# A change to a kernel

A Trainium2 kernel in raw Bass. Each change is traced through the code before it is run; then its result is given, and at the end why.

## The inputs

From the reference program:

~~~python
D_MODEL = 1024
BATCH = 1
SEQ = 512
DEPTH = 2
CHUNK = 64
N_MIXERS = 4
RMS_EPS = 1e-6
A_HEADS = 16
A_HEAD_DIM = D_MODEL // A_HEADS
A_WIDTH = A_HEADS * A_HEAD_DIM
A_LEFT_CHUNKS = 8
A_BAND = (A_LEFT_CHUNKS + 1) * CHUNK
A_MAX_REL = 256
A_REL_SIZE = (CHUNK - 1) + A_MAX_REL + 1
SG_FF = 6 * D_MODEL
SG_HALF = SG_FF // 2
SG_GROUPS = 8
SG_WINDOW = 128
GLA_HEADS = 4
GLA_KEY_WIDTH = D_MODEL // 2
GLA_VALUE_WIDTH = D_MODEL
GLA_DK = GLA_KEY_WIDTH // GLA_HEADS
GLA_DV = GLA_VALUE_WIDTH // GLA_HEADS
GLA_GATE_RANK = 16
GLA_TAU = 16.0
GLA_IN_WIDTH = 2 * GLA_KEY_WIDTH + 2 * GLA_VALUE_WIDTH + GLA_GATE_RANK
SB_HEADS = 16
SB_HEAD_DIM = D_MODEL // SB_HEADS
SB_WIDTH = SB_HEADS * SB_HEAD_DIM
SB_BLOCK = 128
FFN_HIDDEN = 4 * D_MODEL
DEPTH_2 = 1
ATTN_WIDTH = 512
N_HEADS = 8
HEAD_DIM = 64
N_KV_GROUPS = 2
HEADS_PER_GROUP = N_HEADS // N_KV_GROUPS
KV_WIDTH = N_KV_GROUPS * HEAD_DIM
CMP_LEN = 32
CMP_STRIDE = 16
CMP_HIDDEN = 256
SEL_BLOCK = 64
SEL_TOPN = 16
def setup_inputs(seed=0):
    out = dict(first_inputs(seed))
    for name, value in second_inputs(seed + 1).items():
        if name != "x":
            out[name + "_2"] = value
    return out
def setup_inputs(seed=0):
    import zlib
    import numpy as np
    out = dict(_drawn_inputs(seed))
    spreads = {}
    factors = {'norm_mix': 3.529,
     'a_q_gain': 8.0,
     'a_k_gain': 8.0,
     'a_rel_bias': 3.118,
     'b_v_gain': 6.637,
     'b_b_s': 5.618,
     'b_ada_2': 8.0,
     'norm_g_2': 8.0,
     'q_norm_g_2': 8.0,
     'k_cmp_norm_g_2': 21.679,
     'k_slc_norm_g_2': 8.0,
     'k_win_norm_g_2': 8.0,
     'cmp_pos_k_2': 8.0,
     'cmp_pos_v_2': 8.0,
     'cmp_w1_k_2': 6.278,
     'cmp_w2_k_2': 6.613,
     'ssm_a_re_2': 64.0,
     'ssm_a_im_2': 64.0,
     'ssm_log_dt_2': 64.0,
     'ssm_b_re_2': 64.0,
     'ssm_b_im_2': 64.0,
     'ssm_c_re_2': 64.0,
     'ssm_c_im_2': 64.0,
     'glu_w_2': 3.521,
     'glu_b_2': 200.0}
    for name, (base, spread) in spreads.items():
        noise = np.random.default_rng([zlib.crc32(name.encode()), seed]).standard_normal(out[name].shape)
        drawn = base * np.exp(spread * noise) if base else spread * noise
        out[name] = __import__('jax').numpy.asarray(drawn.astype(out[name].dtype))
    for name, factor in factors.items():
        out[name] = (out[name] * factor).astype(out[name].dtype)
    return out
~~~

## The kernel

This version passes the check below. Parts that the changes do not touch are left out, as marked.

~~~python
import concourse.bass as bass
from concourse import mybir
from concourse.alu_op_type import AluOpType as ALU
from contextlib import ExitStack
import math
F32 = mybir.dt.float32
F32R = mybir.dt.float32r
ACT = mybir.ActivationFunctionType
AX = mybir.AxisListType
P = 128
T = 512
D = 1024
KT = D // P
TT = T // P
# ... lines 15 to 18 left out
N_AOUT = 4
# ... lines 20 to 22 left out
QUARTERS = 4
CHUNKS = 3
# ... lines 25 to 39 left out
S_HOUT = S_HGLU + 1
N_SLABS = S_HOUT + 4
# ... lines 42 to 47 stand in the diff
CMP_N, CMP_PAD = 31, 32
G_ALL, CH, ST, L = 32, 16, 64, 8
NCH = T // L
GB = 8
# ... lines 52 to 54 left out
def program(nc, I, out):
    ctx = ExitStack()
    with ctx:
        sems = {}
        def sem(name):
            if name not in sems:
                sems[name] = ctx.enter_context(nc.semaphore(name))
            return sems[name]
        def sb(name, shape, dt=F32):
            return ctx.enter_context(nc.sbuf_tensor(name, shape, dt))
        ARENA = nc.sbuf_base + 31 & ~31
        placed = [0]
        def at(name, offset, shape, dt=F32):
            size = 4 * math.prod(shape[1:])
            assert ARENA + offset + size <= nc.sbuf_usable_end, (name, offset, size)
            return nc.alloc_sbuf_tensor_at(name, shape, dt, offset=ARENA + offset)
        def seq(name, shape, dt=F32):
            o = placed[0]
            placed[0] += 4 * math.prod(shape[1:]) + 31 & ~31
            return at(name, o, shape, dt)
        K = 1024
        placed[0] = 109 * K
        xT = seq("xT", [P, KT, T])
# ... lines 78 to 84 left out
        mod_s = seq("mod_s", [P, 16])
        norm_g = seq("norm_g", [P, 5, KT])
        mod_a = seq("mod_a", [P, KT])
        ident = seq("ident", [P, P])
        ones = seq("ones", [P, P])
        eps = seq("eps", [P, 1])
        rstd = seq("rstd", [P, 32])
# ... lines 92 to 120 stand in the diff
        b_ws = at("b_ws", 80 * K, [P, SG_GROUPS, P])
        b_bs = at("b_bs", 84 * K, [P, SG_GROUPS, P])
# ... lines 123 to 126 left out
        uT = at("uT", 16 * K, [P, 4, T])
        hq = at("hq", 24 * K, [P, 4, T])
# ... lines 129 to 138 stand in the diff
        h_kn = at("h_kn", 64 * K, [P, TT, 256])
        h_kr = at("h_kr", 68 * K, [P, TT, 256])
# ... lines 141 to 150 left out
        h_flag = seq("h_flag", [P, TT])
# ... lines 152 to 178 left out
        U = at("U", 24 * K, [NCH, G_ALL, L * CH])
        UT = at("UT", 40 * K, [P, G_ALL, NCH])
# ... lines 181 to 210 left out
        ps = [ctx.enter_context(nc.psum_tensor(f"ps{b}", [P, 512], F32)) for b in range(8)]
        block = ctx.enter_context(nc.Block())
        class Count:
# ... lines 214 to 218 left out
            def add(self, name, n=1):
                self.at[name] = self.at.get(name, 0) + n
                return self(name)
            def base(self, name):
                return self.at.get(name, 0)
            def loop(self, eng, turns, turn):
                self.turn, before = turn, dict(self.at)
                with eng.Fori(0, turns) as reg:
                    self.reg = reg
                    yield reg
                for name, n in self.at.items():
                    assert n - before.get(name, 0) == turn.get(name, 0), (name, n - before.get(name, 0), turn.get(name, 0))
                    self.at[name] = before.get(name, 0) + turns * turn.get(name, 0)
                self.reg, self.turn = None, {}
        def ps_of(c):
            return ps[c.base("bank") % 8]
        def wait(eng, name, value):
            if not isinstance(value, int) or value > 0:
                eng.wait_ge(sem(name), value)
        A_WALK = [("p", 0), ("p", 1), ("x", 0), ("p", 2), ("x", 1), ("p", 3), ("x", 2), ("v", 0), ("x", 3), ("v", 1)]
        UNITS_A = [(h, it) for h in range(A_HEADS) for it in range(TT)]
        UNITS_H = [(i, g, it, br) for i in range(4) for g in range(H_GROUPS) for it in range(TT) for br in range(N_BR)]
        NUA, NUH = len(UNITS_A), len(UNITS_H)
        @block.sync
# ... lines 243 to 248 stand in the diff
                for s in range(2):
                    sp.wait_ge(sem("lo_done"), i * 2 + (s - 1))
                    sp.dma_start(w_raw[:, s, :], I["slabs"][i * 2 + s]).then_inc(sem(f"raw_in{s}"), 16)
            for m in range(KT):
                sp.wait_ge(sem("x_final"), m + 1)
                sp.dma_start(out[:, m, :], xT[:, m, :]).then_inc(sem("stored"), 16)
            sp.wait_ge(sem("stored"), 16 * KT)
        @block.gpsimd
        def _(gp):
            for s in range(2):
                gp.dma_start(cond[:, s, :], I["c"][s:s + 1, :].to_broadcast([P, D])).then_inc(sem("c_in"), 16)
            gp.memset(ones[:], 1.0).then_inc(sem("ones_set"), 1)
# ... lines 261 to 270 stand in the diff
                    gp.wait_ge(sem("s_done"), TT * (h - 2))
                gp.dma_start(a_bias[:, h % 3, :], I["a_bias"][h]).then_inc(sem(f"bias_in{h % 3}"), 16)
                ada(16 + 2 * h, 18 + 2 * h)
            with gp.Fori(0, ADA_TILES // 2) as i:
                for s in range(2):
                    gp.wait_ge(sem("ada_used"), i * 2 + (ADA_TILES + s - 1))
                    gp.dma_start(ada_raw[:, s, :], I["ada"][i * 2 + (ADA_TILES + s)]).then_inc(sem(f"ada_in{s}"), 16)
# ... lines 278 to 282 left out
                    gp.wait_ge(sem("ada_used"), i * 2 + (2 * ADA_TILES + s - 1))
                    gp.dma_start(ada_raw[:, s, :], I["ada"][i * 2 + (2 * ADA_TILES + s)]).then_inc(sem(f"ada_in{s}"), 16)
            gp.wait_ge(sem("ada_used"), N_ADA)
# ... lines 286 to 301 left out
        def _(pe):
            c = Count()
            mm = nc.tensor.matmul
            def bank(full=False):
                wait(pe, "acc_free", c("bank", -7))
                b = ps_of(c)
                c.add("bank")
                return b
            def three(o, w, x, start, stop, weights_move=False):
                for n, (a, b) in enumerate(((0, 0), (0, 1), (1, 0))):
                    l, r = (x[a], w[b]) if weights_move else (w[a], x[b])
                    last = mm(o, l, r, start=start and n == 0, stop=stop and n == 2)
                return last
            def slab_t(x, nk=KT, tiles=2, ready=None, first=True, final=True, after=None, banks=None, n=T):
                s = c.base("slab") % 2
                wait(pe, "lo_done", c("slab", 1))
                for m in range(tiles):
                    b = banks[m] if banks else bank()
# ... lines 320 to 325 stand in the diff
                    last.then_inc(sem("slab_used" if m == tiles - 1 else "acc_full"), 1)
                    if after:
                        after(m)
                if ready:
                    c.add(ready[1], nk)
                c.add("slab")
            def tile_of(hi, lo):
                return (lambda k: hi[:, k, :]), (lambda k: lo[:, k, :])
            H = tile_of(h_hi, h_lo)
            def panel_natural():
                bs = [bank() for _ in range(TT)]
                for half in range(2):
                    s = c.base("slab") % 2
                    wait(pe, "lo_done", c("slab", 1))
                    for t in range(TT):
# ... lines 341 to 346 stand in the diff
                            last.then_inc(sem("slab_used"), 1)
# ... lines 348 to 366 stand in the diff
                    w = a.shape[0]
# ... lines 368 to 413 stand in the diff
                else:
                    pe.wait_ge(sem("qn_done"), p + 1)
                    for b in range(4):
                        transposes([a_qn[:, p % 2, t, b * P:(b + 1) * P] for t in range(TT)], "xp_full")
            pe.wait_ge(sem("acc_free"), c("bank"))
            def score_a(u):
                h, it = u
                r = slice(HD * (h % 2), HD * (h % 2) + HD)
                return a_qT[r, h // 2, it * P:(it + 1) * P], a_kT[r, h // 2, 0:P * (it + 1)], P * (it + 1)
            attention(UNITS_A, score_a, lambda u, j: a_v[:, j, u[0] * HD:(u[0] + 1) * HD], "")
            pe.wait_ge(sem("o_done"), NUA)
# ... lines 425 to 435 stand in the diff
            for ch in range(CHUNKS):
                for s in range(4):
                    def mix(m):
                        gm = KT * ch + 2 * s + m
                        if gm == 0:
                            pe.wait_ge(sem("bv_scaled"), TT)
                        b = bank()
                        for t in range(TT):
# ... lines 444 to 454 stand in the diff
            b = bank()
            for t in range(TT):
                for k in range(KT):
                    last = three(b[:, t * 24:(t + 1) * 24], (wg_hi[:, k, :], wg_lo[:, k, :]),
                                 (h_hi[:, k, t * P:(t + 1) * P], h_lo[:, k, t * P:(t + 1) * P]), k == 0, k == KT - 1, weights_move=True)
            last.then_inc(sem("gates_full"), 1)
# ... lines 461 to 478 left out
            for kind in range(2):
                for g in range(H_GROUPS):
                    for m in range(2):
                        col = (kind * 2 + g) * HD
                        last = mm(b[0:CMP_PAD, col:col + HD], hdn[:, kind, m, g * CMP_PAD:(g + 1) * CMP_PAD], w2c[:, kind, m, :],
# ... lines 484 to 487 left out
            pe.wait_ge(sem("acc_free"), c("bank"))
            def score_h(u):
                i, g, it, br = u
# ... lines 491 to 494 left out
            def value_h(u, j):
                i, g, it, br = u
# ... lines 497 to 509 left out
            for blk in range(NBLK):
# ... lines 511 to 514 left out
                for q in range(2):
                    b = bank()
                    for g in range(4):
                        last = mm(b[0:CH, g * P:(g + 1) * P], bbo[:, 4 * q + g, :], Hc[:, 4 * q + g, 0:L * CH], start=True, stop=True)
                    last.then_inc(sem("kt_full"), 1)
                pe.wait_ge(sem("gt_done"), 2 * (blk + 1))
                for q in range(2):
                    b = bank()
                    for g in range(GB):
                        last = mm(b[:, g * NCH:(g + 1) * NCH], Gt[:, g, q * P:(q + 1) * P], UT[:, blk * GB + g, :], start=True, stop=True)
# ... lines 525 to 528 left out
                for g in range(GB):
# ... lines 530 to 532 left out
                    last = mm(o1, Hs[:, g, CH:], t_b[:, g, 0:NCH - 1], start=False, stop=True)
# ... lines 534 to 547 left out
        def _(act):
            c = Count()
            A = nc.scalar.activation
            def split():
                n = c.base("split")
                if c.reg is None and n >= N_SLABS:
                    return
                s = n % 2
                act.wait_ge(sem(f"raw_in{s}"), (c("split", -s) if c.reg is None else c("split", -s)) * 8 + 16)
                wait(act, "slab_used", c("split", -1))
                A(w_hi[s][:], w_raw[:, s, :], ACT.Copy).then_inc(sem("hi_done"), 1)
                c.add("split")
            def full(m, tiles=2):
                if m == tiles - 1:
                    act.wait_ge(sem("slab_used"), c("slab", 1))
                else:
                    act.wait_ge(sem("acc_full"), c.add("full"))
                b = ps_of(c)
                c.add("bank")
                return b
            def skip_t(tiles=2):
                split()
                c.add("full", tiles - 1)
                c.add("bank", tiles)
                c.add("slab")
            def natural(use):
                split()
                c.add("slab")
                split()
# ... lines 577 to 589 stand in the diff
                        act.wait_ge(sem("npre"), (KT - 1) * (n - 1) + k + 1)
                    else:
                        act.wait_ge(sem("acc_free"), c("bank"))
                    A(h_hi[:, k, :], pre[:, k, :], ACT.Identity, bias=mod[:, shift + k:shift + k + 1]).then_inc(sem("nhi"), 1)
# ... lines 594 to 634 stand in the diff
            act.wait_ge(sem("c_in"), 32)
            for s in range(2):
# ... lines 637 to 650 stand in the diff
                    natural(None)
                else:
                    c.add("bank", 4)
            attention(UNITS_A, lambda u: P * (u[1] + 1), "")
            for i in range(KT):
# ... lines 656 to 663 stand in the diff
            for p in range(6):
                natural(lambda t, b: A(b_v[:, t, p * 512:(p + 1) * 512], b[:], ACT.Gelu).then_inc(sem("bv_done"), 1))
            act.wait_ge(sem("v_red"), 1)
            A(stat[:, 0:TT], stat[:, 0:TT], ACT.Sqrt, bias=eps[:], scale=1.0 / SG_HALF).then_inc(sem("v_std"), 1)
            for ch in range(CHUNKS):
                for s in range(4):
                    split()
                    for m in range(2):
                        b = full(m)
                        wait(act, "acc_free", c("bank", -1))
                        A(b_u[:], b[:], ACT.Gelu).then_inc(sem("bu_done"), 1)
                        c.add("bank")
# ... lines 676 to 683 stand in the diff
            def square_q(t, b):
                A(h_sq[:, t, :], b[:], ACT.Square).then_inc(sem("h_sq_done"), 1)
            natural(square_q)
            act.wait_ge(sem("h_red"), 1)
            A(rstd[:], stat[:], ACT.Sqrt, bias=eps[:], scale=1.0 / HD).then_inc(sem("h_std"), 1)
            act.wait_ge(sem("hq_done"), 1)
            def square_k(t, b):
                A(h_t1[:, t, :, :], b[:, 0:256].rearrange("p (a b) -> p a b", b=32), ACT.Square).then_inc(sem("h_sq_done"), 1)
# ... lines 692 to 737 left out
                    act.wait_ge(sem("acc_free"), c("bank", -2))
# ... lines 739 to 745 left out
        def _(dve):
            c = Count()
            V = nc.vector
            tt, ts_, stt, cp = V.tensor_tensor, V.tensor_scalar, V.scalar_tensor_tensor, V.tensor_copy
            def step(ins, *more):
                for i in (ins, *more):
                    i.then_inc(sem("dve_step"), 1)
                    c.add("step")
                dve.wait_ge(sem("dve_step"), c("step"))
            def split():
                n = c.base("split")
                if c.reg is None and n >= N_SLABS:
                    return
                s = n % 2
                dve.wait_ge(sem("hi_done"), c("split", 1))
                tt(w_lo[s][:], w_raw[:, s, :], w_hi[s][:].bitcast(F32), ALU.subtract).then_inc(sem("lo_done"), 1)
                c.add("split")
            def full(m, tiles=2):
                if m == tiles - 1:
                    dve.wait_ge(sem("slab_used"), c("slab", 1))
                else:
                    dve.wait_ge(sem("acc_full"), c.add("full"))
                b = ps_of(c)
                c.add("bank")
                return b
            def free(ins, n=1):
                ins.then_inc(sem("acc_free"), n)
# ... lines 773 to 794 stand in the diff
            def natural(use):
                split()
                c.add("slab")
                split()
# ... lines 799 to 809 stand in the diff
                    ts_(diag[:, t, :], ident[:], rstd[:, t:t + 1], None, ALU.mult).then_inc(sem("ndiag"), 1)
                dve.wait_ge(sem("nbc"), n)
                b = ps_of(c)
                c.add("bank")
                for k in range(KT):
                    ins = stt(pre[:, k, :], xT[:, k, :], mod_a[:, k:k + 1], b[:], ALU.mult, ALU.mult)
                    if k < KT - 1:
                        ins.then_inc(sem("npre"), 1)
                    else:
                        free(ins)
                for k in range(KT):
# ... lines 821 to 847 stand in the diff
                            o = 2 * s + m
                            b = full(m)
                            dve.wait_ge(sem("relu_done"), c("hid", o + 1))
                            if o >= 2:
                                dve.wait_ge(sem("hid_lo_done"), c("hid", o - 1))
                            free(stt(relu2[:, o % 2, :], b[:], 0.0, relu[:, o % 2, :], ALU.max, ALU.mult))
# ... lines 854 to 863 stand in the diff
            dve.wait_ge(sem("consts_in"), 96)
            dve.wait_ge(sem("ones_set"), 2)
# ... lines 866 to 871 stand in the diff
                    banks = {}
                    natural(lambda t, b: banks.setdefault(t, b))
                    dve.wait_ge(sem("a_sq_done"), TT * (p + 1))
                    V.tensor_reduce(stat[:], a_sq[:].rearrange("p t (h d) -> p (t h) d", d=HD), AX.X, ALU.add).then_inc(sem("a_red"), 1)
# ... lines 876 to 890 left out
            def mask_a(u):
                h, it = u
                if it == 0:
                    dve.wait_ge(sem(f"bias_in{h % 3}"), 16 * (h // 3 + 1))
                return a_bias[:, h % 3, P * (TT - 1 - it):T]
# ... lines 896 to 904 stand in the diff
                tt(h_lo[:, i, :], ps_of(c)[:], h_hi[:, i, :].bitcast(F32), ALU.subtract).then_inc(sem("xo_lo"), 1)
# ... lines 906 to 912 stand in the diff
            dve.wait_ge(sem("bws_in"), 32)
            V.memset(b_ws[HD:P, :, 0:HD], 0.0).then_inc(sem("bws_masked"), 1)
            for p in range(6):
                def sq(t, b):
                    dve.wait_ge(sem("bv_done"), TT * p + t + 1)
                    v = b_v[:, t, p * 512:(p + 1) * 512]
                    free(V.tensor_tensor_reduce(out=b[:], in0=v, in1=v, scale=1.0, scalar=0.0, op0=ALU.mult, op1=ALU.add,
                                                accum_out=vss[:, t, p:p + 1]))
# ... lines 921 to 927 left out
            for ch in range(CHUNKS):
                for s in range(4):
                    split()
                    for m in range(2):
# ... lines 932 to 936 left out
                        if gm:
                            dve.wait_ge(sem("g_lo_done"), gm)
                        stt(b_vm[:].rearrange("p (n i) -> p n i", i=P), b[:].rearrange("p (n i) -> p n i", i=P), bv_g[:, gm:gm + 1],
# ... lines 940 to 942 left out
                        free(tt(b_vm[:], b_vm[:], b_u[:], ALU.mult), 2)
# ... lines 944 to 950 stand in the diff
            N_SMALL = 17
            banks = {}
            natural(lambda t, b: banks.setdefault(t, b))
            dve.wait_ge(sem("h_sq_done"), TT)
            V.tensor_reduce(stat[:], h_sq[:].rearrange("p t (h d) -> p (t h) d", d=HD), AX.X, ALU.add).then_inc(sem("h_red"), 1)
# ... lines 956 to 1062 left out
            def mask_h(u):
                i, g, it, br = u
                return h_cmask[:, it, :] if br == 0 else h_mask[:, P * (TT - 1 - it):T]
            def combine_h(u, unit):
# ... lines 1067 to 1076 stand in the diff
                    dve.wait_ge(sem("ho_done"), u)
                    ins = stt(o, p_, w, o, ALU.mult, ALU.add)
                ins.then_inc(sem("ho_done"), 1)
            attention(UNITS_H, lambda u: CMP_PAD if u[3] == 0 else P * (u[2] + 1), mask_h, combine_h, "h")
# ... lines 1081 to 1090 left out
            p_ = {k: v[:] for k, v in par.items()}
# ... lines 1092 to 1275 left out
def kernel(**inputs):
# ... lines 1277 to 1281 left out
    def natural(w):
        K, N = w.shape
        return w.reshape(K // 512, 4, 128, N // 512, 512).transpose(3, 0, 2, 1, 4).reshape(-1, 128, SLAB)
    def transposed(w):
        K, N = w.shape
# ... lines 1287 to 1289 left out
    def ffn(l):
        up = np.split(transposed(a["ffn_w1"][l]), QUARTERS)
        return [x for pair in zip(up, down(a["ffn_w2"][l], QUARTERS)) for x in pair]
# ... lines 1293 to 1309 left out
    col = lambda v: v.reshape(-1, 128).T
    ada = lambda m: m.T.reshape(-1, 128, D)
    A = {"slabs": slabs, "ada": np.concatenate([ada(a["ada_w"][0]), ada(a["ada_w"][1]), ada(a["w_ada_2"][0])]),
         "xT": a["x"][0].T.reshape(KT, 128, T).transpose(1, 0, 2), "ident": np.eye(128),
         "norm_g": np.stack([col(a["norm_mix"][0]), col(a["norm_ffn"][0]), col(a["norm_mix"][1]), col(a["norm_ffn"][1]),
                             col(a["norm_g_2"][0])], 1),
         "mod_b": np.concatenate([col(a["ada_b"][0]), col(a["ada_b"][1]), col(a["b_ada_2"][0])], 1),
         "aqk_g": np.stack([np.tile(a["a_q_gain"][0], 2), np.tile(a["a_k_gain"][0], 2)], 1),
         "bv_g": col(a["b_v_gain"][0]), "c": np.concatenate([a["c"], a["c_2"]])}
    p, y = np.arange(128)[:, None], np.arange(T)[None, :]
    bias = a["a_rel_bias"][0][:, np.clip(p - y + 384, -63, 256) + 63]
# ... lines 1321 to 1325 left out
    tiles = lambda m: m.reshape(TT, 128, -1).transpose(1, 0, 2)
    A["h_cmask"] = tiles(np.where(np.arange(CMP_PAD)[None, :] * 16 + 31 <= t[:, None], 0.0, -BIG))
    A["h_cmask"][:, :, CMP_N] = -BIG
    A["h_flag"] = tiles((t >= 31)[:, None])[:, :, 0]
# ... lines 1330 to 1355 left out
    arrays, I = {}, {}
# ... lines 1357 to 1359 left out
        I[name] = nc.dram_tensor(f"in_{name}", v.shape, F32, kind="ExternalInput").ap()
# ... lines 1361 to 1365 left out
~~~

## The check

Each version is built for the chip and then run in the instruction-level simulator with its race detector on. The run must end, and the outputs must be finite and agree with the reference within bounds. A version can fail by a data race, a semaphore race, a deadlock, NaN or inf, wrong values, a read of memory that it has not written, or a refusal by the build. The simulator fills memory that was never written with NaN and refuses most reads of bytes that still belong to an earlier tile.

## Change 1, to the kernel above

~~~diff
--- before.py
+++ after.py
@@ -42,6 +42,7 @@
 ADA_TILES = 48
 ADA2_TILES = 24
 N_ADA = 2 * ADA_TILES + ADA2_TILES
+ADA_FIRST = 12
 A_HEADS, HD = 16, 64
 SG_HALF, SG_GROUPS = 3072, 8
 H_HEADS, H_GROUPS, N_BR = 8, 2, 3
@@ -92,29 +93,30 @@
         stat = seq("stat", [P, 32])
         aqk_g = seq("aqk_g", [P, 2])
         bv_g = seq("bv_g", [P, SG_HALF // P])
-        neg_max = seq("neg_max", [P, 4])
-        row_sum = seq("row_sum", [P, 4])
-        row_inv = seq("row_inv", [P, 4])
+        neg_max = seq("neg_max", [P, 8])
+        row_sum = seq("row_sum", [P, 8])
+        row_inv = seq("row_inv", [P, 8])
         vss = seq("vss", [P, TT, 6])
         ada_raw = at("ada_raw", 93 * K, [P, 2, D])
         cond = at("cond", 101 * K, [P, 2, D])
-        sq_x = at("sq_x", 0, [P, KT, T])
+        ada_first = at("ada_first", 44 * K, [P, ADA_FIRST, D])
+        sq_x = at("sq_x", 40 * K, [P, 2, T])
         diag = at("diag", 16 * K, [P, TT, P])
         pre = at("pre", 18 * K, [P, KT, T])
         hid_hi = at("hid_hi", 0, [P, KT, T], F32R)
         hid_lo = at("hid_lo", 16 * K, [P, KT, T], F32R)
-        relu = at("relu", 34 * K, [P, 2, T])
-        relu2 = at("relu2", 38 * K, [P, 2, T])
+        relu = at("relu", 32 * K, [P, 2, T])
+        relu2 = at("relu2", 36 * K, [P, 2, T])
         a_qT = at("a_qT", 0, [P, A_HEADS // 2, T])
         a_kT = at("a_kT", 16 * K, [P, A_HEADS // 2, T])
         a_v = at("a_v", 32 * K, [P, TT, D])
         a_qn = at("a_qn", 48 * K, [P, 2, TT, 512])
         a_sq = at("a_sq", 64 * K, [P, TT, 512])
-        a_o = at("a_o", 72 * K, [P, TT, D])
+        a_o = at("a_o", 76 * K, [P, TT, D])
         a_bias = at("a_bias", 48 * K, [P, 3, T])
-        a_s = at("a_s", 54 * K, [P, 2, T])
-        a_p = at("a_p", 58 * K, [P, 3, T])
-        a_pt = at("a_pt", 64 * K, [P, 3, T])
+        a_s = at("a_s", 54 * K, [P, 3, T])
+        a_p = at("a_p", 60 * K, [P, 4, T])
+        a_pt = at("a_pt", 68 * K, [P, 3, T])
         b_v = at("b_v", 0, [P, TT, SG_HALF])
         g_hi = at("g_hi", 48 * K, [P, KT, T], F32R)
         g_lo = at("g_lo", 64 * K, [P, KT, T], F32R)
@@ -129,10 +131,10 @@
         hqr = at("hqr", 32 * K, [P, 4, T])
         hk = at("hk", 40 * K, [P, 2, T])
         hv = at("hv", 44 * K, [P, TT, 256])
-        h_p = at("h_p", 48 * K, [P, 3, T])
-        h_pt = at("h_pt", 54 * K, [P, 3, T])
-        h_s = at("h_s", 60 * K, [P, 2, T])
-        h_o = at("h_o", 64 * K, [P, TT, 512])
+        h_p = at("h_p", 48 * K, [P, 4, T])
+        h_pt = at("h_pt", 56 * K, [P, 3, T])
+        h_s = at("h_s", 62 * K, [P, 3, T])
+        h_o = at("h_o", 72 * K, [P, TT, 512])
         h_qn = at("h_qn", 48 * K, [P, TT, 512])
         h_sq = at("h_sq", 56 * K, [P, TT, 512])
         h_qr = at("h_qr", 56 * K, [P, TT, 512])
@@ -243,6 +245,10 @@
         def _(sp):
             for name, tile in (("xT", xT), ("ident", ident), ("norm_g", norm_g), ("mod_b", mod_b), ("aqk_g", aqk_g), ("bv_g", bv_g)):
                 sp.dma_start(tile[:], I[name]).then_inc(sem("consts_in"), 16)
+            q = ADA_FIRST // 4
+            for i in range(4):
+                sp.dma_start(ada_first[:, q * i:q * (i + 1), :], I["ada"][q * i:q * (i + 1)].rearrange("k p d -> p k d"))\
+                  .then_inc(sem(f"first_in{i}"), 16)
             for s in range(2):
                 sp.dma_start(w_raw[:, s, :], I["slabs"][s]).then_inc(sem(f"raw_in{s}"), 16)
             with sp.Fori(1, N_SLABS // 2) as i:
@@ -261,10 +267,10 @@
             gp.memset(eps[:], EPS).then_inc(sem("ones_set"), 1)
             def ada(k0, k1):
                 for k in range(k0, k1):
-                    if k >= 2:
+                    if k >= ADA_FIRST + 2:
                         gp.wait_ge(sem("ada_used"), k - 1)
                     gp.dma_start(ada_raw[:, k % 2, :], I["ada"][k]).then_inc(sem(f"ada_in{k % 2}"), 16)
-            ada(0, 16)
+            ada(ADA_FIRST, 16)
             gp.wait_ge(sem("acc_free"), 40)
             for h in range(A_HEADS):
                 if h >= 3:
@@ -320,6 +326,8 @@
                     for k in range(nk):
                         if ready and m == 0:
                             pe.wait_ge(sem(ready[0]), c(ready[1], k + 1))
+                        if x is H and c.reg is None:
+                            h_ready(k)
                         cols = slice((k * tiles + m) * P, (k * tiles + m + 1) * P)
                         last = three(b[:, 0:n], (w_hi[s][:, cols], w_lo[s][:, cols]), (x[0](k), x[1](k)),
                                      first and k == 0, final and k == nk - 1)
@@ -341,6 +349,7 @@
                         ts = slice(t * P, (t + 1) * P)
                         for kk in range(4):
                             k, cols = 4 * half + kk, slice(kk * 512, (kk + 1) * 512)
+                            h_ready(k)
                             last = three(bs[t][:], (w_hi[s][:, cols], w_lo[s][:, cols]), (h_hi[:, k, ts], h_lo[:, k, ts]),
                                          k == 0, k == KT - 1, weights_move=True)
                         if t == TT - 1:
@@ -348,19 +357,38 @@
                         elif half:
                             last.then_inc(sem("acc_full"), 1)
                     c.add("slab")
-            def norm():
-                pe.wait_ge(sem("nsq"), KT * c.add("norm"))
-                b = bank()
+            def sums(k):
+                if k == 0:
+                    c.add("norm")
+                    norm_bank[0] = bank()
+                pe.wait_ge(sem("nsq"), KT * (c.base("norm") - 1) + k + 1)
                 for t in range(TT):
-                    for k in range(KT):
-                        last = mm(b[:, t:t + 1], sq_x[:, k, t * P:(t + 1) * P], ones[:, 0:1], start=k == 0, stop=k == KT - 1)
+                    last = mm(norm_bank[0][:, t:t + 1], sq_x[:, k % 2, t * P:(t + 1) * P], ones[:, 0:1], start=k == 0 and t == 0,
+                              stop=k == KT - 1, skip_group_check=True)
                 last.then_inc(sem("nsum"), 1)
+            norm_bank = [None]
+            def spread():
                 pe.wait_ge(sem("ndiag"), TT * c("norm"))
                 b = bank()
                 for t in range(TT):
                     last = mm(b[:, t * P:(t + 1) * P], ones[:], diag[:, t, :], start=True, stop=True)
                 last.then_inc(sem("nbc"), 1)
-                pe.wait_ge(sem("nlo"), KT * c("norm"))
+                h_base[0] = KT * (c.base("norm") - 1)
+                h_seen[0] = 0
+            h_base, h_seen = [0], [0]
+            def h_ready(k):
+                if h_seen[0] <= k:
+                    pe.wait_ge(sem("nlo"), h_base[0] + k + 1)
+                    h_seen[0] = k + 1
+            def down_and_sums(x, ready=None):
+                for s in range(4):
+                    def after(m, s=s):
+                        if 2 * s + m >= 2:
+                            sums(2 * s + m - 2)
+                    slab_t(x, ready=ready if s == 0 else None, after=after)
+                sums(KT - 2)
+                sums(KT - 1)
+                spread()
             def transposes(src, signal, parts=P):
                 b, col = bank(), 0
                 for a in src:
@@ -368,46 +396,56 @@
                     last = nc.tensor.transpose(b[0:a.shape[-1], col:col + w], a, ident[0:w, 0:w])
                     col += w
                 last.then_inc(sem(signal), 1)
-            def attention(units, score, value, pre):
+            def attention(units, score, value, pre, extra=lambda s: None):
                 U = len(units)
-                for s in range(U + 3):
+                for s in range(U + 4):
                     if s < U:
                         if s >= 3:
                             pe.wait_ge(sem(pre + "s_done"), s - 2)
                         q, k, n = score(units[s])
                         mm(ps[s % 3][:, 0:n], q, k, start=True, stop=True).then_inc(sem(pre + "s_full"), 1)
-                    u = s - 2
+                    u = s - 3
                     if 0 <= u < U:
                         pe.wait_ge(sem(pre + "p_ready"), u + 1)
-                        if u >= 3:
-                            pe.wait_ge(sem(pre + "pt_ready"), u - 2)
+                        if u >= 2:
+                            pe.wait_ge(sem(pre + "pt_ready"), u - 1)
                         n = score(units[u])[2]
-                        b, pt = ps[3 + u % 3], (a_p if pre == "" else h_p)
+                        b, pt = ps[3 + u % 2], (a_p if pre == "" else h_p)
                         for j in range(0, n, P):
                             w = min(P, n)
-                            last = nc.tensor.transpose(b[0:w, j:j + P], pt[:, u % 3, j:j + w], ident[:])
+                            last = nc.tensor.transpose(b[0:w, j:j + P], pt[:, u % 4, j:j + w], ident[:])
                         last.then_inc(sem(pre + "t_full"), 1)
-                    u = s - 3
+                    u = s - 4
                     if 0 <= u < U:
                         pe.wait_ge(sem(pre + "pt_ready"), u + 1)
-                        if u >= 2:
-                            pe.wait_ge(sem(pre + "o_done"), u - 1)
-                        b, n = ps[6 + u % 2], score(units[u])[2]
+                        if u >= 8:
+                            pe.wait_ge(sem(pre + "o_done"), u - 7)
+                        col, n = HD * (u % 8), score(units[u])[2]
                         pt, nb = (a_pt if pre == "" else h_pt), max(1, n // P)
                         for j in range(nb):
                             w = min(P, n)
-                            last = mm(b[:, 0:HD], pt[0:w, u % 3, j * P:(j + 1) * P], value(units[u], j), start=j == 0, stop=j == nb - 1)
+                            last = mm(ps[5][:, col:col + HD], pt[0:w, u % 3, j * P:(j + 1) * P], value(units[u], j), start=j == 0, stop=j == nb - 1)
                         last.then_inc(sem(pre + "o_full"), 1)
-            def ffn():
-                turn = dict(slab=8, bank=16, hid=KT)
-                for _ in c.loop(pe, QUARTERS, turn):
+                    extra(s)
+            def ffn(norm_next=True):
+                turn, hid = dict(slab=8, bank=16, hid=KT), tile_of(hid_hi, hid_lo)
+                for _ in range(4):
+                    slab_t(H)
+                for s in range(4):
+                    slab_t(hid, ready=("hid_lo_done", "hid") if s == 0 else None)
+                for _ in c.loop(pe, QUARTERS - 2, turn):
                     for _ in range(4):
                         slab_t(H)
                     for s in range(4):
-                        slab_t(tile_of(hid_hi, hid_lo), ready=("hid_lo_done", "hid") if s == 0 else None)
+                        slab_t(hid, ready=("hid_lo_done", "hid") if s == 0 else None)
+                for _ in range(4):
+                    slab_t(H)
+                down_and_sums(hid, ready=("hid_lo_done", "hid"))
             pe.wait_ge(sem("consts_in"), 96)
             pe.wait_ge(sem("ones_set"), 2)
-            norm()
+            for k in range(KT):
+                sums(k)
+            spread()
             for kind, p in A_WALK:
                 if kind != "x":
                     panel_natural()
@@ -425,11 +463,8 @@
             for i in range(KT):
                 transposes([a_o[:, t, i * P:(i + 1) * P] for t in range(TT)], "xo_full")
             pe.wait_ge(sem("xo_lo"), KT)
-            for _ in range(N_AOUT):
-                slab_t(H)
-            norm()
+            down_and_sums(H)
             ffn()
-            norm()
             for _ in range(6):
                 panel_natural()
             pe.wait_ge(sem("bws_masked"), 1)
@@ -444,11 +479,12 @@
                             last = mm(b[:, t * P:(t + 1) * P], b_v[:, t, gm * P:(gm + 1) * P], b_ws[:, gm // 3, :], start=True, stop=True)
                         last.then_inc(sem("mix_full"), 1)
                     slab_t(H, after=mix)
-                for s in range(4):
-                    slab_t(tile_of(g_hi, g_lo), ready=("g_lo_done", "g") if s == 0 else None)
-            norm()
+                if ch < CHUNKS - 1:
+                    for s in range(4):
+                        slab_t(tile_of(g_hi, g_lo), ready=("g_lo_done", "g") if s == 0 else None)
+                else:
+                    down_and_sums(tile_of(g_hi, g_lo), ready=("g_lo_done", "g"))
             ffn()
-            norm()
             panel_natural()
             panel_natural()
             pe.wait_ge(sem("wg_split"), 1)
@@ -577,13 +613,28 @@
                 for t in range(TT):
                     use(t, full(t, TT)) if use else (c.add("bank"), c.add("full", t < TT - 1))
                 c.add("slab")
+            def square(k, frees):
+                if k == 0:
+                    c.add("norm")
+                wait(act, "acc_free", frees)
+                n = KT * (c.base("norm") - 1) + k
+                if n >= 2:
+                    act.wait_ge(sem("nsum"), n - 1)
+                A(sq_x[:, k % 2, :], xT[:, k, :], ACT.Square).then_inc(sem("nsq"), 1)
+            def down_and_squares():
+                frees = c.base("bank")
+                for s in range(4):
+                    split()
+                    square(2 * s, frees + 2 * s + 1)
+                    square(2 * s + 1, frees + 2 * s + 2)
+                    c.add("full")
+                    c.add("bank", 2)
+                    c.add("slab")
             def norm(shift):
-                n = c.add("norm")
-                wait(act, "acc_free", c("bank"))
-                for k in range(KT):
-                    A(sq_x[:, k, :], xT[:, k, :], ACT.Square).then_inc(sem("nsq"), 1)
-                act.wait_ge(sem("nsum"), n)
-                A(stat[:, 0:TT], ps_of(c)[:, 0:TT], ACT.Sqrt, bias=eps[:], scale=1.0 / D).then_inc(sem("nstd"), 1)
+                n = c.base("norm")
+                act.wait_ge(sem("nsum"), KT * n)
+                b = ps[(c.base("bank") - 5) % 8] if c.base("bank") else ps[0]
+                A(stat[:, 0:TT], b[:, 0:TT], ACT.Sqrt, bias=eps[:], scale=1.0 / D).then_inc(sem("nstd"), 1)
                 c.add("bank", 2)
                 for k in range(KT):
                     if k < KT - 1:
@@ -594,41 +645,43 @@
             def attention(units, width, pre):
                 U = len(units)
                 S, Pm, PT = (a_s, a_p, a_pt) if pre == "" else (h_s, h_p, h_pt)
-                for s in range(U + 2):
-                    if s < U:
-                        n = width(units[s])
-                        act.wait_ge(sem(pre + "s_done"), s + 1)
-                        if s >= 3:
-                            act.wait_ge(sem(pre + "t_full"), s - 2)
-                        if s >= 4:
-                            act.wait_ge(sem(pre + "inv_done"), s - 3)
-                        A(Pm[:, s % 3, 0:n], S[:, s % 2, 0:n], ACT.Exp, bias=neg_max[:, s % 4:s % 4 + 1], scale=-1.0,
-                          accum_out=row_sum[:, s % 4:s % 4 + 1]).then_inc(sem(pre + "p_ready"), 1)
-                    u = s - 2
+                for s in range(U + 3):
+                    u = s - 3
                     if 0 <= u < U:
                         n = width(units[u])
                         w = min(P, n)
                         act.wait_ge(sem(pre + "t_full"), u + 1)
                         if u >= 3:
                             act.wait_ge(sem(pre + "o_full"), u - 2)
-                        A(PT[0:w, u % 3, 0:max(P, n)], ps[3 + u % 3][0:w, 0:max(P, n)], ACT.Copy).then_inc(sem(pre + "pt_ready"), 1)
+                        A(PT[0:w, u % 3, 0:max(P, n)], ps[3 + u % 2][0:w, 0:max(P, n)], ACT.Copy).then_inc(sem(pre + "pt_ready"), 1)
+                    if s < U:
+                        n = width(units[s])
+                        act.wait_ge(sem(pre + "s_done"), s + 1)
+                        if s >= 4:
+                            act.wait_ge(sem(pre + "t_full"), s - 3)
+                        if s >= 8:
+                            act.wait_ge(sem(pre + "inv_done"), s - 7)
+                        A(Pm[:, s % 4, 0:n], S[:, s % 3, 0:n], ACT.Exp, bias=neg_max[:, s % 8:s % 8 + 1], scale=-1.0,
+                          accum_out=row_sum[:, s % 8:s % 8 + 1]).then_inc(sem(pre + "p_ready"), 1)
             def ffn():
-                turn = dict(slab=8, split=8, bank=16, full=8, hid=KT, used=8)
-                for _ in c.loop(act, QUARTERS, turn):
-                    for s in range(4):
-                        split()
-                        for m in range(2):
-                            g = 2 * s + m
-                            b = full(m)
-                            A(relu[:, g % 2, :], b[:], ACT.Relu).then_inc(sem("relu_done"), 1)
-                            if g:
-                                high(g - 1, 1)
-                        c.add("slab")
-                    high(KT - 1, 0)
-                    for s in range(4):
-                        skip_t()
-                    c.add("hid", KT)
-                    c.add("used", 8)
+                turn = dict(slab=8, split=8, bank=16, full=8)
+                for part in range(3):
+                    for _ in (c.loop(act, QUARTERS - 2, turn) if part == 1 else range(1)):
+                        for s in range(4):
+                            split()
+                            for m in range(2):
+                                g = 2 * s + m
+                                b = full(m)
+                                A(relu[:, g % 2, :], b[:], ACT.Relu).then_inc(sem("relu_done"), 1)
+                                if g:
+                                    high(g - 1, 1)
+                            c.add("slab")
+                        high(KT - 1, 0)
+                        if part < 2:
+                            for s in range(4):
+                                skip_t()
+                        else:
+                            down_and_squares()
             def high(g, behind):
                 act.wait_ge(sem("acc_free"), c("bank", -behind))
                 A(hid_hi[:, g, :], relu2[:, g % 2, :], ACT.Copy).then_inc(sem("hid_hi_done"), 1)
@@ -637,14 +690,16 @@
                 A(cond[:, s, :], cond[:, s, :], ACT.Silu).then_inc(sem("cond_done"), 1)
             act.wait_ge(sem("consts_in"), 96)
             act.wait_ge(sem("ones_set"), 2)
+            for k in range(KT):
+                square(k, 0)
             split()
             norm(0)
             for kind, p in A_WALK:
                 if kind == "p":
-                    def square(t, b):
+                    def square_a(t, b):
                         wait(act, "a_red", p)
                         A(a_sq[:, t, :], b[:], ACT.Square).then_inc(sem("a_sq_done"), 1)
-                    natural(square)
+                    natural(square_a)
                     act.wait_ge(sem("a_red"), p + 1)
                     A(rstd[:], stat[:], ACT.Sqrt, bias=eps[:], scale=1.0 / HD).then_inc(sem("a_std"), 1)
                 elif kind == "v":
@@ -656,8 +711,7 @@
                 act.wait_ge(sem("xo_full"), i + 1)
                 A(h_hi[:, i, :], ps_of(c)[:], ACT.Copy).then_inc(sem("xo_hi"), 1)
                 c.add("bank")
-            for _ in range(N_AOUT):
-                skip_t()
+            down_and_squares()
             norm(24)
             ffn()
             norm(48)
@@ -676,8 +730,11 @@
                         act.wait_ge(sem("acc_free"), c("bank"))
                         A(g_hi[:, 2 * s + m, :], b_vm[:], ACT.Copy).then_inc(sem("g_hi_done"), 1)
                     c.add("slab")
-                for _ in range(4):
-                    skip_t()
+                if ch < CHUNKS - 1:
+                    for _ in range(4):
+                        skip_t()
+                else:
+                    down_and_squares()
             norm(72)
             ffn()
             norm(96)
@@ -773,22 +830,33 @@
             def freed():
                 dve.wait_ge(sem("acc_free"), c("bank"))
             def ada(n, which):
-                k0, first = c.base("ada"), c("ada")
-                for o in range(n):
-                    s = (k0 + o) % 2
-                    dve.wait_ge(sem(f"ada_in{s}"), c("ada", -s) * 8 + 16)
-                    V.tensor_tensor_reduce(out=ada_raw[:, s, :], in0=ada_raw[:, s, :], in1=cond[:, which, :], scale=1.0,
-                                           scalar=0.0, op0=ALU.mult, op1=ALU.add, accum_out=mod_s[:, o:o + 1]).then_inc(sem("ada_used"), 1)
+                for _ in range(n):
+                    o, s = c.base("ada") - ada_base[0], c.base("ada") % 2
+                    first = c.reg is None and c.base("ada") < ADA_FIRST
+                    if first:
+                        dve.wait_ge(sem(f"first_in{c.base('ada') * 4 // ADA_FIRST}"), 16)
+                    else:
+                        dve.wait_ge(sem(f"ada_in{s}"), c("ada", -s - ADA_FIRST) * 8 + 16)
+                    w = ada_first[:, c.base("ada"), :] if first else ada_raw[:, s, :]
+                    V.tensor_tensor_reduce(out=w, in0=w, in1=cond[:, which, :], scale=1.0, scalar=0.0, op0=ALU.mult, op1=ALU.add,
+                                           accum_out=mod_s[:, o:o + 1]).then_inc(sem("ada_used"), 1)
                     c.add("ada")
+            ada_base = [0]
+            def ada_put():
+                n, first = c.base("ada") - ada_base[0], c("ada", ada_base[0] - c.base("ada"))
                 dve.wait_ge(sem("ada_used"), c("ada"))
                 tt(mod[:, bass.ds(first, n)], mod_s[:, 0:n], mod_b[:, bass.ds(first, n)], ALU.add).then_inc(sem("mod_done"), 1)
                 c.add("mod")
                 dve.wait_ge(sem("mod_done"), c("mod"))
-            def residual(g):
+                ada_base[0] = c.base("ada")
+            def residual(g, extra=lambda s: None, norm_next=False):
                 for s in range(4):
                     split()
+                    extra(s)
                     for m in range(2):
                         o = 2 * s + m
+                        if norm_next and o == 3:
+                            c.add("bank")
                         b = full(m)
                         free(stt(xT[:, o, :], b[:], mod[:, g + o:g + o + 1], xT[:, o, :], ALU.mult, ALU.add))
                     c.add("slab")
@@ -799,11 +867,10 @@
                 for t in range(TT):
                     use(t, full(t, TT))
                 c.add("slab")
-            def norm(i, shift, gather=None):
+            def norm(i, shift):
                 n = c.add("norm")
                 step(stt(mod_a[:], mod[:, shift + 8:shift + 16], 1.0, norm_g[:, i, :], ALU.add, ALU.mult))
                 dve.wait_ge(sem("nstd"), n)
-                c.add("bank")
                 free(V.reciprocal(rstd[:, 0:TT], stat[:, 0:TT]))
                 freed()
                 for t in range(TT):
@@ -821,27 +888,33 @@
                     dve.wait_ge(sem("nhi"), KT * (n - 1) + k + 1)
                     stt(h_lo[:, k, :], pre[:, k, :], mod[:, shift + k:shift + k + 1], h_hi[:, k, :].bitcast(F32), ALU.add, ALU.subtract)\
                         .then_inc(sem("nlo"), 1)
-            def attention(units, width, mask, combine, pre):
+            def attention(units, width, mask, combine, pre, extra=lambda s: None):
                 U = len(units)
                 S = a_s if pre == "" else h_s
-                for s in range(U + 3):
+                for s in range(U + 4):
                     if s < U:
                         n = width(units[s])
                         dve.wait_ge(sem(pre + "s_full"), s + 1)
-                        if s >= 2:
-                            dve.wait_ge(sem(pre + "p_ready"), s - 1)
-                        V.tensor_tensor_reduce(out=S[:, s % 2, 0:n], in0=ps[s % 3][:, 0:n], in1=mask(units[s]), scale=-1.0,
-                                               scalar=3e38, op0=ALU.add, op1=ALU.min, accum_out=neg_max[:, s % 4:s % 4 + 1])\
+                        if s >= 3:
+                            dve.wait_ge(sem(pre + "p_ready"), s - 2)
+                        V.tensor_tensor_reduce(out=S[:, s % 3, 0:n], in0=ps[s % 3][:, 0:n], in1=mask(units[s]), scale=-1.0,
+                                               scalar=3e38, op0=ALU.add, op1=ALU.min, accum_out=neg_max[:, s % 8:s % 8 + 1])\
                          .then_inc(sem(pre + "s_done"), 1)
-                    u = s - 3
+                    extra(s)
+                    u = s - 4
                     if 0 <= u < U:
                         dve.wait_ge(sem(pre + "p_ready"), u + 1)
-                        V.reciprocal(row_inv[:, u % 4:u % 4 + 1], row_sum[:, u % 4:u % 4 + 1]).then_inc(sem(pre + "inv_done"), 1)
+                        V.reciprocal(row_inv[:, u % 8:u % 8 + 1], row_sum[:, u % 8:u % 8 + 1]).then_inc(sem(pre + "inv_done"), 1)
                         dve.wait_ge(sem(pre + "inv_done"), u + 1)
                         combine(u, units[u])
             def ffn(g, tiles, which):
                 turn = dict(slab=8, split=8, bank=16, full=8, hid=KT, ada=tiles, mod=1)
-                for _ in c.loop(dve, QUARTERS, turn):
+                share = [(tiles * (s + 1)) // 8 - tiles * s // 8 for s in range(8)]
+                for part in range(3):
+                    ada_base[0] = c.base("ada")
+                    for _ in (c.loop(dve, QUARTERS - 2, turn) if part == 1 else range(1)):
+                        quarter(g, share, which, part == 2)
+            def quarter(g, share, which, last):
                     for s in range(4):
                         split()
                         for m in range(2):
@@ -854,10 +927,11 @@
                             if o:
                                 low(o - 1)
                         c.add("slab")
+                        ada(share[s], which)
                     low(KT - 1)
                     c.add("hid", KT)
-                    ada(tiles, which)
-                    residual(g)
+                    residual(g, lambda s: ada(share[4 + s], which), last)
+                    ada_put()
             def low(o):
                 dve.wait_ge(sem("hid_hi_done"), c("hid", o + 1))
                 tt(hid_lo[:, o, :], relu2[:, o % 2, :], hid_hi[:, o, :].bitcast(F32), ALU.subtract).then_inc(sem("hid_lo_done"), 1)
@@ -866,6 +940,8 @@
             dve.wait_ge(sem("cond_done"), 2)
             split()
             ada(16, 0)
+            ada_put()
+            c.add("bank")
             norm(0, 0)
             for kind, p in A_WALK:
                 if kind == "p":
@@ -896,9 +972,11 @@
             def combine_a(u, unit):
                 h, it = unit
                 dve.wait_ge(sem("o_full"), u + 1)
-                ts_(a_o[:, it, h * HD:(h + 1) * HD], ps[6 + u % 2][:, 0:HD], row_inv[:, u % 4:u % 4 + 1], None, ALU.mult).then_inc(sem("o_done"), 1)
-                if it == TT - 1:
-                    ada(2, 0)
+                ts_(a_o[:, it, h * HD:(h + 1) * HD], ps[5][:, HD * (u % 8):HD * (u % 8) + HD], row_inv[:, u % 8:u % 8 + 1], None, ALU.mult).then_inc(sem("o_done"), 1)
+                if it % 2:
+                    ada(1, 0)
+                if it == TT - 1 and h % 4 == 3:
+                    ada_put()
             attention(UNITS_A, lambda u: P * (u[1] + 1), mask_a, combine_a, "")
             for i in range(KT):
                 dve.wait_ge(sem("xo_hi"), i + 1)
@@ -906,7 +984,7 @@
                 dve.wait_ge(sem("xo_lo"), i + 1)
                 free(V.engine_nop())
                 c.add("bank")
-            residual(16)
+            residual(16, norm_next=True)
             norm(1, 24)
             ffn(40, 12, 0)
             norm(2, 48)
@@ -944,7 +1022,7 @@
                         dve.wait_ge(sem("g_hi_done"), gm + 1)
                         tt(g_lo[:, 2 * s + m, :], b_vm[:], g_hi[:, 2 * s + m, :].bitcast(F32), ALU.subtract).then_inc(sem("g_lo_done"), 1)
                     c.add("slab")
-                residual(64)
+                residual(64, norm_next=ch == CHUNKS - 1)
             norm(3, 72)
             ffn(88, 6, 1)
             norm(4, 96)
@@ -1067,10 +1145,10 @@
                 i, g, it, br = unit
                 hp = 2 * i + g
                 w = wbr[:, u % 4:u % 4 + 1]
-                step(stt(w, row_inv[:, u % 4:u % 4 + 1], h_flag[:, it:it + 1] if br == 0 else 1.0,
+                step(stt(w, row_inv[:, u % 8:u % 8 + 1], h_flag[:, it:it + 1] if br == 0 else 1.0,
                          h_gts[:, it, N_BR * hp + br:N_BR * hp + br + 1], ALU.mult, ALU.mult))
                 dve.wait_ge(sem("ho_full"), u + 1)
-                o, p_ = h_o[:, it, hp * HD:(hp + 1) * HD], ps[6 + u % 2][:, 0:HD]
+                o, p_ = h_o[:, it, hp * HD:(hp + 1) * HD], ps[5][:, HD * (u % 8):HD * (u % 8) + HD]
                 if br == 0:
                     ins = ts_(o, p_, w, None, ALU.mult)
                 else:
~~~

### Trace

1. Hunks in diff order.
 - Constant `ADA_FIRST = 12`.
 - Layout: `neg_max`, `row_sum`, `row_inv` get 8 columns. New `ada_first` takes 44K–92K. `sq_x` shrinks to two slots at 40K–44K. `relu` and `relu2` move to 32K and 36K. `a_s`, `a_p`, `a_pt`, `a_o` and `h_p`, `h_pt`, `h_s`, `h_o` are re-placed.
 - sync: four loads with `first_in0..3`. gpsimd: `ada` starts at tile 12.
 - PE: `norm` is split into `sums`/`spread`, with `h_ready` per k. Attention has one more stage, transposes go to banks 3–4, and outputs to eight 64-column slices of bank 5. `ffn` is unrolled as first, loop of 2, last.
 - ACT: `square`, `down_and_squares`, reordered attention, and `ffn` in three parts.
 - DVE: `ada`/`ada_put`, `residual(norm_next)`, attention slots, `quarter`, and both combines on bank 5.

2. Are the new ada tiles counted right? `ada_first` is 12·4K = 48K, ending at 92K below `ada_raw` at 93K. Tiles 0–2 wait `first_in0`, and tile 11 waits `first_in3`. Tile 12 has s = 0 and waits `(12-0-12)*8+16 = 16`; tile 13 also waits for 16; tile 14 waits for 32, the second load on slot 0. gpsimd issues tile 14 after `ada_used` ≥ 13, so tile 12 has been consumed. In ffn the shares of 12 are 1,2,1,2,1,2,1,2, and `ada_put` adds 12 columns at `c("ada", -12)`. The parity stays even per turn. The counts agree.

3. Does attention still produce 32 tiles? `if it % 2: ada(1, 0)` gives two per head, and `ada_put` runs every fourth head with n = 8 of 16 columns. Bias for head h is needed at DVE step 4h. gpsimd has by then waited for `ada_used` ≥ 16+2(h-1), whose last tile follows combine 4h-5 at DVE step 4h-1. No cycle forms.

4. Does the norm bank index agree on the three engines? With first index b, PE takes b, b+1, b+2 for outputs, then `sums(0)` takes b+3, outputs take b+4..b+8, and `spread` b+9. ACT's base after eight is b+8, and `ps[(c.base("bank") - 5) % 8]` is b+3. DVE skips one at `o == 3`, so output 3 is b+4. The first norm uses `ps[0]`. The next user of b+3's bank is b+11, allocated after `spread` has waited for `ndiag`, hence after the reciprocal that frees it. Agreement holds despite the late free.

5. Can the sums lose bits or race on `sq_x`? Only k = 0, t = 0 has `start`. It clears the bank's bits, so t = 1..3 overwrite and later k add; the Trainium skill's PSUM page states that per-column rule. Square n waits `nsum` ≥ n-1, so slot n%2 was read. Square o waits `acc_free` ≥ base+o+1, the free of residual o. Both orders are covered.

6. Does the pipeline of slabs and squares deadlock? PE slab 1 needs ACT's split of turn 0, which precedes `square(0)`. `sums(0)` then needs output 0 of slab 0, already freed by DVE. Turn 1's split needs slab 0 used, and `square(2)` needs `nsum` 1. The last turn repeats this. It proceeds.

7. Does `h_ready` cover removed `nlo` waits? The first panel or up slab after `spread` waits k+1 for k = 0..7, then `h_seen` is 8; the loop turns follow an unrolled quarter that has waited. ACT's first `relu` at 32K overlaps `pre` k = 7, but `acc_full` comes after PE waited for all eight `nlo`. Covered.

8. Do the new slots hold in attention? `a_s` %3: DVE waits `p_ready` ≥ s-2, the exp of s-3. `a_p` %4: exp s waits `t_full` ≥ s-3. Banks 3–4: transposes wait `pt_ready` ≥ u-1, the copy of u-2. `a_pt` %3: copy waits `o_full` ≥ u-2. `row_sum` %8: exp waits `inv_done` ≥ s-7. Addresses: `a_s` 54–60K, `a_p` 60–68K, `a_pt` 68–74K, `a_o` 76–92K, all disjoint. Whether something unseen shares `h_o` at 72–80K lies in omitted lines.

9. What orders the two engines on bank 5? PE writes `ps[5][:, col:col + HD]` after `pt_ready` ≥ u+1 and, for u ≥ 8, `o_done` ≥ u-7. DVE reads `ps[5][:, HD * (u % 8):...]` after `o_full` ≥ u+1. Unit 0 is read at DVE step 4 into `a_o`. Unit 1 is written at PE step 5, columns 64–127 of the same bank and partitions. PE's waits before that write are `s_done` ≥ 3 (DVE step 2), `p_ready` ≥ 3 and `pt_ready` ≥ 2. None includes `o_done` ≥ 1.

10. Is there an indirect order? ACT's copy of unit 1 is at ACT step 4, after exp 3, which needs `s_done` ≥ 4 (DVE step 3). DVE's combine of unit 0 follows `s_done` 5. PE would need `s_done` ≥ 5 to inherit it, yet at step 5 it has only 3. In the other direction DVE's combine waits `o_full` ≥ 1, not 2. A middle unit, u = 20, gives the same: write 21 waits `o_done` ≥ 14, read 20 signals 21. So read u and write u+1 are unordered, and with DVE delayed up to seven writes can meet one read.

11. Do disjoint columns excuse it? The Trainium skill's PSUM page says a TensorE write and a VectorE access to one bank and quadrant collide even at different addresses, and asks for guards by bank and quadrant. The old `ps[6 + u % 2]` with `o_done` ≥ u-1 kept the two on different banks. The columns are safe from overwriting, but the bank is not. The `h` attention uses the same code.

12. Ranking: ada counts, norm banks, squares and slots close on printed lines. The unordered PE write and DVE read of bank 5 is present from the second attention unit on. The forecast is a PSUM bank conflict reported as a race. The doubt is whether the detector judges by bank or only by bytes; by bytes this version would be likely to pass.

Verdict before the run: it fails with a data race (chance of passing: 36 in 100).

### Result

The version failed with a data race.

~~~text
PsumBankConflict: PSUM bank conflict (core 0): PE WRITE(ps5) and the earlier DVE READ(ps5) both use PSUM bank 5, partitions 0-31, and nothing orders them: the earlier instruction is DVE instruction #132 and engine PE is only synchronized with DVE instructions through #128.
Prior Instruction I-12122 : DVE TensorScalarPtr wait:S[o_full]>=1 out=[dt.float32@a_o_88_set:[[4096, 128], [1, 64]]] in=[dt.float32@ps5_set:[[512, 128], [1, 64]], dt.float32@row_inv_71_set:[[8, 128], [1, 1]]] op0=AluOpType.mult reverse0=False op1=AluOpType.bypass reverse1=False apply_transpose=False is_tensor_scalar_addr=False is_scalar_tensor_tensor=False is_tensor_tensor_scan=False negate_second_output=False  update:S[o_done]++1
Current Instruction I-1248 :  PE Matmult wait:S[pt_ready]>=2 out=[dt.float32@ps5_set+64:[[512, 128], [1, 64]]] in=[dt.float32@a_v_85_set:[[4096, 128], [1, 64]], dt.float32@a_pt_92_set+512:[[1536, 128], [1, 128]]] start_tensor_calc=True stop_tensor_calc=False tile_size=(128, 128) tile_position=(0, 0) 
  Fi
~~~

## Trying a fix

Steps 9 to 11 found this. DVE #132 reads unit 0's `ps5` columns after `o_full` ≥ 1; the PE matmul with `pt_ready` ≥ 2 writes unit 1 at `ps5+64`, synchronized only through DVE #128. Rotating banks 5, 6 and 7, with `o_done` ≥ u-2, supplies the order in both attentions.

~~~diff
--- before.py
+++ after.py
@@ -419,11 +419,11 @@
                     if 0 <= u < U:
                         pe.wait_ge(sem(pre + "pt_ready"), u + 1)
-                        if u >= 8:
-                            pe.wait_ge(sem(pre + "o_done"), u - 7)
-                        col, n = HD * (u % 8), score(units[u])[2]
+                        if u >= 3:
+                            pe.wait_ge(sem(pre + "o_done"), u - 2)
+                        b, n = ps[5 + u % 3], score(units[u])[2]
                         pt, nb = (a_pt if pre == "" else h_pt), max(1, n // P)
                         for j in range(nb):
                             w = min(P, n)
-                            last = mm(ps[5][:, col:col + HD], pt[0:w, u % 3, j * P:(j + 1) * P], value(units[u], j), start=j == 0, stop=j == nb - 1)
+                            last = mm(b[:, 0:HD], pt[0:w, u % 3, j * P:(j + 1) * P], value(units[u], j), start=j == 0, stop=j == nb - 1)
                         last.then_inc(sem(pre + "o_full"), 1)
                     extra(s)
@@ -973,5 +973,5 @@
                 h, it = unit
                 dve.wait_ge(sem("o_full"), u + 1)
-                ts_(a_o[:, it, h * HD:(h + 1) * HD], ps[5][:, HD * (u % 8):HD * (u % 8) + HD], row_inv[:, u % 8:u % 8 + 1], None, ALU.mult).then_inc(sem("o_done"), 1)
+                ts_(a_o[:, it, h * HD:(h + 1) * HD], ps[5 + u % 3][:, 0:HD], row_inv[:, u % 8:u % 8 + 1], None, ALU.mult).then_inc(sem("o_done"), 1)
                 if it % 2:
                     ada(1, 0)
@@ -1149,5 +1149,5 @@
                          h_gts[:, it, N_BR * hp + br:N_BR * hp + br + 1], ALU.mult, ALU.mult))
                 dve.wait_ge(sem("ho_full"), u + 1)
-                o, p_ = h_o[:, it, hp * HD:(hp + 1) * HD], ps[5][:, HD * (u % 8):HD * (u % 8) + HD]
+                o, p_ = h_o[:, it, hp * HD:(hp + 1) * HD], ps[5 + u % 3][:, 0:HD]
                 if br == 0:
                     ins = ts_(o, p_, w, None, ALU.mult)
~~~

Write u reuses the bank of unit u-3, whose read `o_done` ≥ u-2 covers; reads u-2 and u-1 use other banks. Scores keep banks 0 to 2 and transposes 3 and 4. The awaited combine is at DVE step u+1, before PE step u+4, so no cycle forms. The remaining risk is a fault the early stop hid, such as the moved `h_o` against left-out tiles. Chance of passing: 77 in 100.

The patched version passed the check.

The run confirms that no unordered pair in one bank is left for the detector; the patched version was not run on a chip. The patch cures the fault: three banks rotate, and each reuse waits for the read three units back. It gives up the eight 64-column slices in one bank, their reuse distance of eight units, and banks 6 and 7 as unused. `combine_h` was mended with `combine_a`; no run tested its hunk alone.

## Why change 1 failed

The deciding rule is bank × 32-partition quadrant, whatever the columns; it comes from the Trainium skill's PSUM page. Before the change, `ps[6 + u % 2]` with `o_done` ≥ u-1 kept neighbouring units in different banks and ordered each reuse after the read two units back.

A chip would be exposed too: that page measured a TensorE write overlapping a VectorE read in one bank and quadrant as `PSUM_COLLISION`, mostly with wrong read data.

The trace in hindsight. The forecast of change 1 was right. Steps 9 to 11 decided it, with the exact pair of the message.

Step 10 has three false counts. "at step 5 it has only 3" omits what PE inherits through `pt_ready` ≥ 2: the step's own chain gives `s_done` 4. "PE would need `s_done` ≥ 5 to inherit it" should say 6: in DVE step 4 the fifth increment is issued before the combine of unit 0, and the sixth, at DVE step 5, comes after it. "up to seven writes can meet one read" should be two, away from the last units: the copy of unit u+3 follows exp u+5, hence `s_done` u+6 at DVE step u+5, after the combine of unit u at step u+4. There only writes u+1 and u+2 are unordered with read u. At the end no later exp follows, so read U-5 is unordered with all four writes that remain, which is the most that occurs.

The result settles step 12's doubt: the detector judges by bank and partitions, not bytes. Step 8's question about `h_o` rested on left-out lines; the patched version passed with `h_o` where change 1 put it.

To carry over. When a change packs outputs of several pipelined units into column slices of one PSUM bank, check that any two accesses to one bank and quadrant by different engines, reads and writes alike, are ordered. Here each TensorE write had to be ordered against every VectorE read of the bank, not only against the last read of its own columns.
